# A change to a kernel

A Trainium2 kernel in raw Bass. Each change is traced through the code before it is run; then its result is given, and at the end why.

## The inputs

From the reference program:

~~~python
D_MODEL = 1024
BATCH = 1
SEQ = 1024
DEPTH = 1
DEC_BATCH = 8
DEC_SEQ = 4
PAST_LEN = 8192
PAGE_SIZE = 128
SSM_D_INNER = 1536
SSM_HEAD_DIM = 64
SSM_HEADS = SSM_D_INNER // SSM_HEAD_DIM
SSM_GROUPS = 4
SSM_HEADS_PER_GROUP = SSM_HEADS // SSM_GROUPS
SSM_STATE = 128
SSM_CONV = 4
SSM_CHUNK = 128
SSM_CONV_DIM = SSM_D_INNER + 2 * SSM_GROUPS * SSM_STATE
GM_WIDTH = 512
GM_GROUPS = 4
GM_GROUP_DIM = GM_WIDTH // GM_GROUPS
GM_CHUNK = 128
IN_DIM = SSM_D_INNER + SSM_CONV_DIM + SSM_HEADS + 2 * GM_WIDTH
MEM_LEN = 256
MEM_HEADS = 4
MEM_HEAD_DIM = D_MODEL // MEM_HEADS
MOE_GROUPS = 4
MOE_EXPERTS_PER_GROUP = 4
MOE_EXPERTS = MOE_GROUPS * MOE_EXPERTS_PER_GROUP
MOE_TOP_K = 2
MOE_D_FF = 512
MOE_BLOCK = 128
NORM_EPS = 1e-6
kernel_name = 'hybrid_ssd_gmlp_hmoe_decode_step'
~~~

The reference program's inputs, by name, type and shape:

~~~text
x_prompt: float32 [1, 1024, 1024]
x_sample: float32 [8, 4, 1024]
mem_prompt: float32 [1, 256, 1024]
state_ssm: float32 [1, 8, 24, 64, 128]
state_conv: float32 [1, 8, 3, 2560]
cache_mem_k: float32 [1, 8, 256, 4, 256]
cache_mem_v: float32 [1, 8, 256, 4, 256]
norm_mix: float32 [1, 1024]
w_in: float32 [1, 1024, 5144]
conv_w: float32 [1, 4, 2560]
conv_b: float32 [1, 2560]
dt_bias: float32 [1, 24]
a_log: float32 [1, 24]
d_skip: float32 [1, 24]
ssm_norm: float32 [1, 1536]
w_a_proj: float32 [1, 1536, 1024]
gm_ln_g: float32 [1, 512]
gm_ln_b: float32 [1, 512]
gm_ws: float32 [1, 4, 128, 128]
gm_bs: float32 [1, 4, 128]
w_b_proj: float32 [1, 512, 1024]
w_gate: float32 [1, 1024, 2048]
b_gate: float32 [1, 2048]
w_out: float32 [1, 1024, 1024]
norm_mem: float32 [1, 1024]
norm_memkv: float32 [1, 1024]
w_mem_q: float32 [1, 1024, 1024]
w_mem_k: float32 [1, 1024, 1024]
w_mem_v: float32 [1, 1024, 1024]
w_mem_o: float32 [1, 1024, 1024]
norm_ffn: float32 [1, 1024]
w_router_group: float32 [1, 1024, 4]
b_router_group: float32 [1, 4]
w_router_expert: float32 [1, 1024, 16]
b_router_expert: float32 [1, 4, 4]
w_expert_gate: float32 [1, 16, 1024, 512]
w_expert_up: float32 [1, 16, 1024, 512]
w_expert_down: float32 [1, 16, 512, 1024]
norm_final: float32 [1024]
~~~

## The kernel

This version passes the check below. Parts that the changes do not touch are left out, as marked.

~~~python
from contextlib import ExitStack
import numpy as np
import concourse.bass as bass
import concourse.mybir as mybir
from concourse.alu_op_type import AluOpType as ALU
ACT = mybir.ActivationFunctionType
AX = mybir.AxisListType.X
F32 = mybir.dt.float32
I32 = mybir.dt.int32
U32 = mybir.dt.uint32
F32R = mybir.dt.float32r
P = 128
BANK = 512
D = 1024
SEQ = 1024
NB, LS = 8, 4
NS = NB * LS
T = SEQ + NS
NC = SEQ // P
NT = NC + 1
# ... lines 21 to 34 left out
NE = NG * EPG
FF = 512
FK = FF // P
EPS = 1e-6
# ... lines 39 to 47 left out
    def __init__(self, eng, sem, base=0):
        self.eng, self.sem, self.base, self.n = eng, sem, base, 0
# ... lines 50 to 60 left out
        self.ctx = ExitStack()
        self.names, self.sems, self.n_out = [], [], 0
    def sb(self, name, shape, dt=F32, ctx=None):
        if name in self.names:
            name = f"{name}_{len(self.names)}"
        self.names.append(name)
        return (ctx or self.ctx).enter_context(self.nc.sbuf_tensor(name, list(shape), dt))
# ... lines 68 to 70 left out
    def alias(self, name, shape, at):
        return self.nc.alloc_sbuf_tensor_at(name, list(shape), F32R, offset=at)
    def alias32(self, name, shape, at):
        return self.nc.alloc_sbuf_tensor_at(name, list(shape), F32, offset=at)
# ... lines 75 to 77 left out
    def sem(self, name):
        s = self.nc.alloc_semaphore(name)
        self.sems.append(s)
        return s
    def keep_busy(self, bank, n):
        for _ in range(n):
            self.nc.tensor.matmul(self.psum[:, bank, 0:P], self.ident[:], self.ident[:], start=True, stop=True)
# ... lines 85 to 97 left out
    ps = g.psum
# ... lines 99 to 128 left out
def stage_norm(g, tag, x, gain, dst, tiles, x_dram=None):
    nc, ps = g.nc, g.psum
# ... lines 131 to 135 left out
        ss = g.sb("n_ss", [P, tiles], ctx=ctx)
        ms = g.sb("n_ms", [P, tiles], ctx=ctx)
        rstd = g.sb("n_rstd", [P, tiles], ctx=ctx)
        s_x = g.sem(tag + "_x_loaded")
        s_zero = g.sem(tag + "_x_padded")
        s_sq = g.sem(tag + "_squares")
        s_ms = g.sem(tag + "_means")
# ... lines 143 to 198 left out
    nc.tensor.matmul(out, ah, w_h, start=start, stop=False)
    nc.tensor.matmul(out, ah, w_l, start=False, stop=False)
    return nc.tensor.matmul(out, al, w_h, start=False, stop=stop)
# ... lines 202 to 204 left out
        self.s_w = [g.sem(f"t_w_loaded{i}") for i in range(2)]
        self.w_in = g.d["w_in"][0].rearrange("(k p) n -> p k n", p=P)
    def load(self, sp, q, col):
        sp.dma_start(self.w[:, q], self.w_in[:, :, col]).then_inc(self.s_w[q], 16)
# ... lines 209 to 215 left out
        self.s_x = [g.sem(f"r_x_loaded{i}") for i in range(self.RING)]
# ... lines 217 to 230 left out
        for name, at in VEC.items():
# ... lines 232 to 237 left out
        for dst, name in ((g.dtb[:], "dt_bias"), (g.dskip[:], "d_skip"), (g.lng[:], "gm_ln_g"),
                          (g.lnb[:], "gm_ln_b"), (g.bs[:].rearrange("p g t -> p (g t)"), "gm_bs")):
# ... lines 240 to 242 left out
        src = d["x_prompt"][0][t * P:(t + 1) * P, :] if t < NC else d["x_sample"].rearrange("b t n -> (b t) n")
        sp.dma_start(self.x[0:src.shape[0], q, :], src).then_inc(self.s_x[q], 16)
    def load(self, sp):
        self.load_x(sp, 0)
        sp.dma_start(self.gain, self.g.flat["norm_mix"].partition_broadcast(P)).then_inc(self.s_gain, 16)
        for p in range(DK // 2):
            sp.dma_start(self.w[:, 0, 2 * p:2 * p + 2, :], self.w_in[:, 2 * p:2 * p + 2, COL_V:COL_V + BANK]
                         ).then_inc(self.s_w0[p], 16)
        for t in range(1, self.RING):
            self.load_x(sp, t)
def stage_rows(g, first):
    nc, ps = g.nc, g.psum
# ... lines 255 to 259 left out
    with ExitStack() as ctx:
        wh = g.sb("r_w_high", [P, DK, BANK], F32R, ctx=ctx)
        wl = g.sb("r_w_low", [P, DK, BANK], F32R, ctx=ctx)
# ... lines 263 to 266 left out
        junk = zs[:, 0:2, :].rearrange("p b n -> p (b n)")
# ... lines 268 to 275 left out
        ah, al = g.acs_parts
        s_at, s_ahr, s_alr, s_ast = (g.sem("r_acs_" + n) for n in ("turned", "high", "low", "stored"))
        s_sq, s_ms, s_xr, s_xn, s_tr, s_xz = (g.sem("r_x_" + n) for n in (
            "squared", "mean", "rstd", "normed", "turned", "padded"))
        s_w = [g.sem(f"r_w_loaded{i}") for i in range(2)]
# ... lines 281 to 295 left out
        s_hh, s_hl = g.sem("r_act_high"), g.sem("r_act_low")
        s_wh, s_wl, s_wf = g.sem("r_w_high_ready"), g.sem("r_w_low_ready"), g.sem("r_w_parts_used")
        s_dh, s_dl = g.sem("r_wdt_high_ready"), g.sem("r_wdt_low_ready")
        s_vt, s_stt, s_ve, s_aexp = g.sem("r_vec_turned"), g.sem("r_state_turned"), g.sem("r_vec_read"), g.sem("r_alog_exp")
        s_hr, s_vs = g.sem("r_sample_raw"), g.sem("r_sample_v_stored")
        PW, VB = 4, 5
# ... lines 302 to 475 left out
            def square(t):
                act.wait_ge(first.s_x[t % RING], 16 * (t // RING + 1))
                if t:
                    act.wait_ge(s_sq, t)
                nc.scalar.activation(junk, x[:, t % RING, :], ACT.Square, accum_out=xs[:, t:t + 1]).then_inc(s_sq, 1)
# ... lines 481 to 546 left out
            def normed(t):
                dve.wait_ge(s_xr, t + 1)
                nc.vector.scalar_tensor_tensor(x[:, t % RING, :], x[:, t % RING, :], xs[:, t:t + 1], gr,
                                               ALU.mult, ALU.mult).then_inc(s_xn, 1)
# ... lines 551 to 654 left out
    nc, ps = g.nc, g.psum
# ... lines 656 to 658 left out
        w, s_w = first.w, first.s_w
        wh = g.sb("t_w_high", [P, 2, DK, P], F32R, ctx=ctx)
        wl = g.sb("t_w_low", [P, 2, DK, P], F32R, ctx=ctx)
# ... lines 662 to 670 left out
        s_wh, s_wl = g.sem("t_w_high_ready"), g.sem("t_w_low_ready")
# ... lines 672 to 898 left out
def stage_ssd(g):
    nc, ps = g.nc, g.psum
    hh, hl = g.hT_high, g.hT_low
    w_gate = g.d["w_gate"][0].rearrange("(k p) n -> p k n", p=P)
    XW = R * HD
# ... lines 904 to 922 left out
        y = g.sb("s_y", [P, 2, XW], ctx=ctx)
# ... lines 924 to 926 left out
        junk = g.sb("s_junk", [P, XW], ctx=ctx)
        h = g.sb("s_h", [P, G, XW], ctx=ctx)
        ss = g.sb("s_ss", [P, G], ctx=ctx)
        rs = g.sb("s_rs", [P, G], ctx=ctx)
        wh = g.sb("s_w_high", [P, 2, DK, P], F32R, ctx=ctx)
        wl = g.sb("s_w_low", [P, 2, DK, P], F32R, ctx=ctx)
# ... lines 933 to 935 left out
        s_dl = [g.sem(f"s_sums_loaded{i}") for i in range(2)]
# ... lines 937 to 939 left out
        s_xr, s_e, s_ss, s_yn, s_ye = (g.sem("s_" + x) for x in (
            "x_rows", "exp", "squares", "y_normed", "yT_written"))
        s_mn, s_cbm, s_att, s_y1, s_y2, s_h = (g.sem("s_" + x) for x in (
            "differences_clamped", "cb_masked", "att", "y1", "y2", "h_updated"))
        s_xdd, s_hd, s_y3, s_yz, s_ms, s_rs = (g.sem("s_" + x) for x in (
            "xdd", "h_decayed", "y3", "yz", "mean", "rstd"))
        s_ht, s_ho = g.sem("s_h_turned"), g.sem("s_h_rows_ready")
        s_w = [g.sem(f"s_w_loaded{i}") for i in range(2)]
        s_wh, s_wl = g.sem("s_w_high_ready"), g.sem("s_w_low_ready")
# ... lines 949 to 970 left out
            def load(c, gg):
                x = g.x_scr[c].rearrange("p f t -> p f t")
                sp.dma_start(xin[:, gg, 0:3, :], x[:, 3 * gg:3 * gg + 3, :]).then_inc(s_in[gg], 16)
                sp.dma_start(xin[:, gg, 3:5, :], x[:, XF + gg:CF:G, :]).then_inc(s_in[gg], 16)
# ... lines 975 to 1264 left out
def stage_ssd_sample(g, merge):
    nc, ps, c = g.nc, g.psum, NC
    XW = R * HD
    gain = VEC["ssm_norm"]
    RING, OUTS, PT = 5, 3, 3
    h_in = g.d["state_ssm"][0].rearrange("b (h e) p n -> h (e p) b n", e=P // HD)
    h_out = g.out["ssm_s"].rearrange("b (f p) n -> f p b n", p=P)
    XR, BR, XG, CB, AC, TA, YO, YD = 0, 3, 4, 5, 6, 7, 4, 7
# ... lines 1273 to 1296 left out
        junk = g.sb("q_junk", [P, XW], ctx=ctx)
        ss = g.sb("q_ss", [P, 1], ctx=ctx)
# ... lines 1299 to 1312 left out
        s_y, s_sq, s_ms, s_rs, s_yn, s_yt = (g.sem("q_" + x) for x in (
            "y_chain", "squares", "mean", "rstd", "y_normed", "y_turned"))
# ... lines 1315 to 1317 left out
            def load(u):
                sp.dma_start(h0[:, u % RING], h_in[u]).then_inc(s_h0[u % RING], 16)
# ... lines 1320 to 1522 left out
class MergeIn:
    KT = XF + GMF
    KS = (slice(XF, KT), slice(0, XF))
    def __init__(self, g, at):
        self.g, self.at = g, at
        self.w = g.alias32("m_w", [P, self.KT, P], at)
        self.s_w = [g.sem(f"m_w_loaded{i}") for i in range(2)]
        self.s_yb = [g.sem(f"q_prompt_y_loaded{i}") for i in range(3)]
        self.s_ho = [g.sem(f"q_h_stored{i}") for i in range(3)]
        self.src = [g.d[n][0].rearrange("(k p) n -> p k n", p=P) for n in ("w_b_proj", "w_a_proj")]
    def load(self, sp, f, q):
        sp.dma_start(self.w[:, self.KS[q]], self.src[q][:, :, bass.ds(f * P, P)]).then_inc(self.s_w[q], 16)
def stage_merge(g, first, query_w):
    nc, ps, d = g.nc, g.psum, g.d
    yh, yl = g.y_parts
    uh, ul = g.u_parts
    KT, KS = first.KT, first.KS
# ... lines 1540 to 1542 left out
        wh = g.sb("m_w_high", [P, KT, P], F32R, ctx=ctx)
        wl = g.sb("m_w_low", [P, KT, P], F32R, ctx=ctx)
        gt = g.sb("m_gates", [P, 2, T], ctx=ctx)
        mo = g.sb("m_out", [P, 2, T], ctx=ctx)
        s_w, s_yb, s_ho = first.s_w, first.s_yb, first.s_ho
# ... lines 1548 to 1550 left out
        s_wh, s_wl = g.sem("m_w_high_ready"), g.sem("m_w_low_ready")
# ... lines 1552 to 1671 left out
def stage_out_query(g, x, x_dram, w, qT, qT_at, kv_at, mem):
    nc, ps, d = g.nc, g.psum, g.d
    wv = d["w_out"][0].rearrange("(k p) n -> p k n", p=P)
    wq = d["w_mem_q"][0].rearrange("(k p) n -> p k n", p=P)
    PW, AP_, MB, TB = 4, 3, 4, 6
    TPP = NT // AP_
    QC = P // NS
    with ExitStack() as ctx:
        wh = g.alias("v_w_high", [P, DK, BANK], qT_at + DK * BANK * 4)
        wl = g.alias("v_w_low", [P, DK, BANK], kv_at)
        act_T, al = g.R1T, g.R1_low
        ah = g.sb("v_act_high", [P, DK, T], F32R, ctx=ctx)
        xn = g.sb("v_xn", [P, 2, D], ctx=ctx)
        gr = g.sb("v_gain", [P, D], ctx=ctx)
        ss = g.sb("v_squares", [P, NT], ctx=ctx)
# ... lines 1687 to 1690 left out
        s_w = [[g.sem(f"v_w_loaded{j}_{p}") for p in range(PW)] for j in range(2)]
        s_x, s_gr = g.sem("v_x_loaded"), g.sem("v_gain_loaded")
# ... lines 1693 to 1695 left out
        s_z, s_az, s_mm, s_ad, s_ah, s_al, s_wh, s_wl, s_wf = (g.sem("v_" + n) for n in (
            "x_padded", "act_padded", "product", "added", "act_high", "act_low", "w_high", "w_low", "w_parts_used"))
        s_sq, s_ms, s_rs, s_xn, s_tr, s_hh, s_hl = (g.sem("v_" + n) for n in (
            "squared", "mean", "rstd", "normed", "turned", "h_high", "h_low"))
# ... lines 1700 to 1841 left out
            def square(c):
                act.wait_ge(s_ad, order(1, c) + 1)
                if c >= 2:
                    act.wait_ge(s_tr, c - 1)
                nc.scalar.activation(xn[:, c % 2, :], x[:, c, :], ACT.Square, accum_out=ss[:, c:c + 1]).then_inc(s_sq, 1)
            def h_high(c):
                act.wait_ge(s_tr, c + 1)
                nc.scalar.activation(ah[:, :, cols(c)], turned(c), ACT.Copy).then_inc(s_hh, 1)
# ... lines 1850 to 1904 left out
            def normed(c):
                dve.wait_ge(s_rs, c + 1)
                nc.vector.scalar_tensor_tensor(xn[:, c % 2, :], x[:, c, :], ss[:, c:c + 1], gr[:],
                                               ALU.mult, ALU.mult).then_inc(s_xn, 1)
# ... lines 1909 to 1954 left out
        self.rows = g.alias32("km_rows", [P, MT, D], rows_at)
# ... lines 1956 to 1958 left out
        self.s_gr, self.s_w = g.sem("k_gain_loaded"), g.sem("k_first_w_loaded")
        self.s_sq, self.s_ms, self.s_rs, self.s_xn = (g.sem("k_" + x) for x in ("squared", "mean", "rstd", "normed"))
    def load(self, sp):
        d = self.g.d
        for t in range(MT):
            sp.dma_start(self.rows[:, t, :], d["mem_prompt"][0][t * P:(t + 1) * P, :]).then_inc(self.s_mem[t], 16)
        sp.dma_start(self.gain, self.g.flat["norm_memkv"].partition_broadcast(P)).then_inc(self.s_gr, 16)
        wk = d["w_mem_k"][0].rearrange("(k p) n -> p k n", p=P)
        for p in range(self.EARLY):
            sp.dma_start(self.w[:, p], wk[:, 2 * p:2 * p + 2, 0:BANK]).then_inc(self.s_w, 16)
def stage_memory(g, kT, vr, first):
    nc, ps, d = g.nc, g.psum, g.d
    wkv = [d[n][0].rearrange("(k p) n -> p k n", p=P) for n in ("w_mem_k", "w_mem_v")]
    KT, PB, RING, PW = 0, 4, 4, 4
# ... lines 1973 to 2019 left out
            def product(n):
                j, t = n // MT, n % MT
                pe.wait_ge(s_ml, min(n + 1, MT))
                if n >= 4:
                    pe.wait_ge(s_ev, n - 3)
                for k in range(DK):
                    if t == 0 and k % 2 == 0:
                        pe.wait_ge(s_wl, PW * j + k // 2 + 1)
                    mm = matmul3(nc, ps[:, PB + n % 4, :], mh[:, k, t * P:(t + 1) * P], ml_[:, k, t * P:(t + 1) * P],
                                 wh[:, j % 2, k, :], wl[:, j % 2, k, :], k == 0, k == DK - 1)
                mm.then_inc(s_mm, 1)
# ... lines 2031 to 2094 left out
def stage_attention(g, qT, kT, vr, oT, mem_o):
# ... lines 2096 to 2100 left out
    with ExitStack() as ctx:
# ... lines 2102 to 2125 left out
            def load(ring, src, n, sem):
                sp.dma_start(ring[:, n % 2], src[n].rearrange("(t p) n -> p t n", p=P)).then_inc(sem[n % 2], 16)
# ... lines 2128 to 2235 left out
        def _(act):
            def exp(m):
                for i in range(2):
# ... lines 2239 to 2241 left out
                    nc.scalar.activation(pr[:, m % 2, i, :], ps[:, S + m % 2, i * ML:(i + 1) * ML], ACT.Exp,
                                         bias=nb[:, m % 2, i:i + 1], scale=SCALE,
                                         accum_out=sm[:, m % 2, i:i + 1]).then_inc(s_e, 1)
# ... lines 2245 to 2254 left out
            def sample_exp(n):
                act.wait_ge(t_nb, n + 1)
                nc.scalar.activation(prs[:], ps[:, SS, 0:ML], ACT.Exp, bias=st[:, 1:2], scale=SCALE,
                                     accum_out=st[:, 2:3]).then_inc(t_e, 1)
# ... lines 2259 to 2270 left out
        def _(dve):
# ... lines 2272 to 2277 left out
            def normed(m):
                q = m % 2
                dve.wait_ge(s_e, 2 * m + 2)
                nc.vector.reciprocal(ri[:, q, :], sm[:, q, :]).then_inc(s_ri, 1)
                dve.wait_ge(s_ri, m + 1)
                nc.vector.tensor_tensor(pr[:, q], pr[:, q], last(ri[:, q, :], ML), ALU.mult).then_inc(s_pn, 1)
# ... lines 2284 to 2332 left out
def stage_o_router(g, act_T, w, x, m):
    nc, ps, d = g.nc, g.psum, g.d
    NR = NG + NE
    PW, MB, TQ, LG, PR, CN, TB = 4, 4, 4, 6, 7, 0, 1
# ... lines 2337 to 2341 left out
    with ExitStack() as ctx:
        wh = g.sb("o_w_high", [P, DK, BANK], F32R, ctx=ctx)
        wl = g.sb("o_w_low", [P, DK, BANK], F32R, ctx=ctx)
        ah = g.sb("o_act_high", [P, DK, TP], F32R, ctx=ctx)
        al = g.R1_low
# ... lines 2347 to 2349 left out
        ss = g.sb("o_ss", [P, NT], ctx=ctx)
# ... lines 2351 to 2375 left out
        dst = g.sb("o_dest", [P, 2, NT], ctx=ctx)
# ... lines 2377 to 2392 left out
        s_gr, s_w, s_xst = g.sem("o_gain_loaded"), g.sem("o_w_loaded"), [g.sem(f"o_xg_stored{i}") for i in range(2)]
        s_res = [g.sem(f"o_residual_stored{i}") for i in range(NT)]
        s_mm, s_ad, s_ah, s_al, s_wh, s_wl, s_wf = (g.sem("o_" + n) for n in (
            "product", "added", "act_high", "act_low", "w_high", "w_low", "w_parts_used"))
        s_sq, s_ms, s_rstd, s_xg = g.sem("o_squares"), g.sem("o_means"), g.sem("o_rstd_ready"), g.sem("o_xg_ready")
        s_tr, s_ha, s_hd, s_lt = g.sem("o_turned"), g.sem("o_hT_even"), g.sem("o_hT_odd"), g.sem("o_tile_logits")
        s_c, s_c2, s_v, s_x, s_p, s_pr, s_tb, s_oh = (g.sem("o_" + n) for n in (
# ... lines 2400 to 2456 left out
        def _(pe):
# ... lines 2458 to 2465 left out
            def product(j, c):
# ... lines 2467 to 2540 left out
        def _(act):
# ... lines 2542 to 2549 left out
            def square(t):
                act.wait_ge(s_ad, NT + t + 1)
                if t >= 2:
                    act.wait_ge(s_tr, t - 1)
                    act.wait_ge(s_xst[t % 2], 16 * (t // 2))
                nc.scalar.activation(xg[:, t % 2, :], x[:, t, :], ACT.Square, accum_out=ss[:, t:t + 1]).then_inc(s_sq, 1)
# ... lines 2556 to 2578 left out
        def _(dve):
# ... lines 2580 to 2598 left out
            def normed(t):
                dve.wait_ge(s_rstd, t + 1)
                nc.vector.scalar_tensor_tensor(xg[:, t % 2, :], x[:, t, :], ss[:, t:t + 1], gr[:],
                                               ALU.mult, ALU.mult).then_inc(s_xg, 1)
# ... lines 2603 to 2728 left out
PC = DK * FF // 2
PIECES = 6
GU = 4
DW = PIECES - GU
def place_pieces(g):
# ... lines 2734 to 2736 left out
    g.pieces = g.big[:, 0:PIECES * PC].rearrange("p (q n) -> p q n", n=PC)
    g.s_piece = [g.sem(f"e_piece_loaded{i}") for i in range(PIECES)]
    def load_piece(sp, e, p):
        half, kt = p % 2, (DK, DK, FK)[p // 2] // 2
        src = weights[p // 2][e][:, half * kt:(half + 1) * kt, :]
        sp.dma_start(g.pieces[:, p, :].rearrange("p (k n) -> p k n", k=kt), src).then_inc(g.s_piece[p], 16)
    g.load_piece = load_piece
# ... lines 2744 to 2750 stand in the diff
        wl = g.sb("e_w_low", [P, PIECES, PC], F32R, ctx=ctx)
        tab = m.tab
        idx = g.sb("e_idx", [P, 1], U32, ctx=ctx)
        rows = g.sb("e_rows", [P, 1], U32, ctx=ctx)
        xb = g.sb("e_x", [P, D], ctx=ctx)
        xh = g.sb("e_xT_high", [P, DK, P], F32R, ctx=ctx)
        xl = g.sb("e_xT_low", [P, DK, P], F32R, ctx=ctx)
        sg = g.sb("e_silu", [P, FF], ctx=ctx)
        hh = g.sb("e_h", [P, FF], ctx=ctx)
        hth = g.sb("e_hT_high", [P, FK, P], F32R, ctx=ctx)
        htl = g.sb("e_hT_low", [P, FK, P], F32R, ctx=ctx)
        ob = g.sb("e_out", [P, D], ctx=ctx)
# ... lines 2763 to 2783 stand in the diff
        s_x = g.sem("e_x_gathered")
        s_wh, s_wl, s_dh, s_dl, s_xt, s_xh, s_xl, s_g, s_u, s_sg, s_h, s_ht, s_hh, s_hl, s_dn, s_oc, s_o, s_of = (
            g.sem("e_" + x) for x in (
                "w_high", "w_low", "down_high", "down_low", "x_turned", "x_high", "x_low", "gate", "up", "silu",
                "h", "h_turned", "h_high", "h_low", "down", "out_copied", "out_stored", "out_free"))
        block = ctx.enter_context(nc.Block("experts"))
        def rows_of(c):
            return P if c < NC else NS
        def start(eng, e):
            return eng.value_load(m.start[0:1, bass.ds(e, 1)], min_val=0, max_val=NBLK)
        def more(eng, e):
            return eng.value_load(m.more[0:1, bass.ds(e, 1)], min_val=0, max_val=NBLK)
# ... lines 2796 to 2813 stand in the diff
                for p in pieces:
                    if p < GU:
                        sp.wait_ge(s_wl, (e - 1) * GU + p + 1)
                    else:
                        sp.wait_ge(s_dl, (e - 1) * DW + p - GU + 1)
                    g.load_piece(sp, e, p)
            load(1, range(GU))
# ... lines 2821 to 2837 stand in the diff
                pool.wait_ge(s_xt, b + 1)
                pool.sem_inc(s_go, 1)
                nc.gpsimd.tensor_copy(idx[:], tab[:, bass.ds(b, 1)]).then_inc(s_ix, 1)
                pool.wait_ge(s_ix, b + 1)
                pool.sem_inc(s_go, 1)
                nc.gpsimd.indirect_dma_start(
                    out=xb[:], out_offset=None, in_=g.h_scr,
                    in_offset=bass.IndirectOffsetOnAxis(ap=idx[:, 0:1], axis=0)).then_inc(s_x, 16)
            def finish(b):
# ... lines 2847 to 2851 left out
                nc.gpsimd.indirect_dma_start(
                    out=g.res_scr, out_offset=bass.IndirectOffsetOnAxis(ap=rows[:, 0:1], axis=0),
                    in_=ob[:], in_offset=None, compute_op=ALU.add).then_inc(s_o, 16)
                pool.wait_ge(s_o, b * 16 + 16)
                pool.sem_inc(s_of, 1)
            for b in range(3):
# ... lines 2858 to 2915 stand in the diff
            pe.sem_inc(s_xt, 1)
            def turn(b):
                pe.wait_ge(s_x, b * 16 + 16)
                pe.wait_ge(s_xl, b)
                for k in range(DK):
# ... lines 2921 to 2933 stand in the diff
                return mm
            def hidden(e, b):
                pe.wait_ge(s_xl, b + 1)
                pe.wait_ge(s_sg, b)
                product(GA, xh, xl, 0, DK, FF, 0, lambda i: pe.wait_ge(s_wl, e * GU + 1 + i)).then_inc(s_g, 1)
                pe.wait_ge(s_h, b)
                product(UP, xh, xl, 2, DK, FF, 0, lambda i: pe.wait_ge(s_wl, e * GU + 3 + i)).then_inc(s_u, 1)
                turn(b + 1)
            def down(e, b):
                pe.wait_ge(s_hl, b + 1)
                pe.wait_ge(s_oc, b)
# ... lines 2945 to 2979 stand in the diff
                return nc.scalar.activation(dst, src, ACT.Copy)
            def turned(b):
                act.wait_ge(s_xt, b + 2)
                act.wait_ge(s_u, b)
                copy_(xh[:].rearrange("p k t -> p (k t)"), flat(ps[:, X:X + 2, :])).then_inc(s_xh, 1)
# ... lines 2985 to 2990 left out
            def silu(b):
                act.wait_ge(s_g, b + 1)
                act.wait_ge(s_h, b)
                nc.scalar.activation(sg[:], ps[:, GA, :], ACT.Silu).then_inc(s_sg, 1)
            def h_high(b):
                act.wait_ge(s_ht, b + 1)
                act.wait_ge(s_dn, b)
                copy_(hth[:].rearrange("p k t -> p (k t)"), ps[:, HT, :]).then_inc(s_hh, 1)
            def down_parts(e):
# ... lines 3000 to 3029 stand in the diff
                if not final:
                    high(e + 1, 0)
                    high(e + 1, 1)
                turned(b + 1)
# ... lines 3034 to 3048 stand in the diff
            high(0, 1)
# ... lines 3050 to 3056 stand in the diff
                dve.wait_ge(s_xh, b + 1)
                nc.vector.tensor_tensor(xl[:].rearrange("p k t -> p (k t)"), flat(ps[:, X:X + 2, :]),
                                        xh[:].bitcast(F32).rearrange("p k t -> p (k t)"), ALU.subtract).then_inc(s_xl, 1)
            def low(e, p):
                dve.wait_ge(s_wh, e * GU + p + 1)
                nc.vector.tensor_tensor(wl[:, p, :], raw[:, p, :], wh[:, p, :].bitcast(F32),
# ... lines 3063 to 3068 left out
            def h_low(b):
                dve.wait_ge(s_hh, b + 1)
                nc.vector.tensor_tensor(htl[:].rearrange("p k t -> p (k t)"), ps[:, HT, :],
                                        hth[:].bitcast(F32).rearrange("p k t -> p (k t)"), ALU.subtract).then_inc(s_hl, 1)
            def down_parts(e):
                for p in range(GU, PIECES):
# ... lines 3075 to 3086 stand in the diff
                    low(e + 1, 1)
                gated(b)
                turned(b + 1)
# ... lines 3090 to 3124 stand in the diff
        self.row = g.sb("row", [P, NBLK + 1], ctx=ctx)
        self.tw = g.sb("tw", [P, NBLK + 2], ctx=ctx)
        self.start = g.sb("start", [P, NE], I32, ctx=ctx)
        self.more = g.sb("more", [P, NE], I32, ctx=ctx)
def build(nc, d, out, stages=99):
    g = Prog(nc, d, out, stages)
    flat = {}
# ... lines 3132 to 3144 left out
    g.res_scr = nc.dram_tensor("res_scr", [T + P, D], F32, kind="Internal").ap()
# ... lines 3146 to 3275 left out
~~~

## The check

Each version is built for the chip and then run in the instruction-level simulator with its race detector on. The run must end, and the outputs must be finite and agree with the reference within bounds. A version can fail by a data race, a semaphore race, a deadlock, NaN or inf, wrong values, a read of memory that it has not written, or a refusal by the build. The simulator fills memory that was never written with NaN and refuses most reads of bytes that still belong to an earlier tile.

## Change 1, to the kernel above

~~~diff
--- before.py
+++ after.py
@@ -2744,7 +2744,7 @@
 FAR = 65536.0
 def stage_experts(g, m):
     nc, ps, d = g.nc, g.psum, g.d
-    X, GA, UP, HT, DN = 0, 2, 3, 4, 5
+    X, GA, UP, HT, DN, SPREAD = 0, 2, 3, 4, 5, 7
     with ExitStack() as ctx:
         raw, s_w = g.pieces, g.s_piece
         wh = g.sb("e_w_high", [P, PIECES, PC], F32R, ctx=ctx)
@@ -2763,21 +2763,35 @@
         far = g.sb("e_sample_rows", [P, NBLK + 1], ctx=ctx)
         row_s = g.sb("e_sample_row", [P, NBLK + 1], U32, ctx=ctx)
         free = [g.big[:, i * D:(i + 1) * D] for i in range(2 * NT)]
-        held = GU * PC // D
+        held = DW * PC // D
         kept = PIECES * PC // D
-        x = free[kept:] + free[0:NT - (2 * NT - kept)]
-        gf, rr, r1, ly = free[held - 4:held]
-        junk = g.sb("e_y_squares", [P, 2, D], ctx=ctx)
-        ss = g.sb("e_squares", [P, NT + 2], ctx=ctx)
-        rows0, idx_s, idx_s1 = (g.sb("e_" + n, [P, 1], U32, ctx=ctx) for n in ("rows_last", "idx_sample", "idx_sample_before"))
+        raw_l = g.big[:, 0:DW * PC].rearrange("p (q n) -> p q n", n=PC)
+        wl_l = g.alias("e_last_down_low", [P, DW, PC], g.big_at)
+        wh_l = g.alias("e_last_down_high", [P, DW, PC], g.big_at + kept * D * 4)
+        x = free[kept + held:] + free[held:kept]
+        x, gf = x[0:NT], x[NT]
+        order = [NC] + list(range(NC))
+        groups = (order[0:2], order[2:5], order[5:8], order[8:9])
+        rr, r1 = (g.sb("e_" + n, [P, D], ctx=ctx) for n in ("last_rows", "before_rows"))
+        ss = g.sb("e_squares", [P, NT + 3], ctx=ctx)
+        rows0, rows1, idx_s, idx_s1 = (g.sb("e_" + n, [P, 1], U32, ctx=ctx) for n in (
+            "rows_last", "rows_before", "idx_sample", "idx_sample_before"))
+        to_p, to_s = (g.sb("e_" + n, [P, 1], U32, ctx=ctx) for n in ("before_to_prompt", "before_to_sample"))
+        row_l, row_b, far_b, tw_l, both = (g.sb("e_" + n, [P, 1], ctx=ctx) for n in (
+            "row_last", "row_before", "sample_row_before", "weight_last", "in_both"))
+        diag = g.sb("e_rows_diagonal", [P, P], ctx=ctx)
+        same = g.sb("e_same_row", [P, P], ctx=ctx)
         s_far, s_main, s_gf, s_rr = (g.sem("e_" + n) for n in ("sample_rows", "others_added", "gain_loaded", "last_rows_gathered"))
         s_l = [g.sem(f"e_x_loaded{i}") for i in range(NT)]
-        s_fo = g.sem("e_y_stored")
+        s_fs, s_fo = g.sem("e_y_sample_stored"), g.sem("e_y_stored")
         s_ss, s_ms, s_rs, s_y = (g.sem("e_y_" + n) for n in ("squares", "mean", "rstd", "ready"))
-        s_last, s_la, s_lx = (g.sem("e_last_" + n) for n in ("out", "added", "indices"))
-        s_r1 = g.sem("e_before_rows_gathered")
-        s_lss, s_lms, s_lrs, s_ly, s_lo = ([g.sem(f"e_{w}_{n}") for w in ("before", "last")] for n in (
-            "squares", "mean", "rstd", "ready", "stored"))
+        s_lx, s_dg, s_rt, s_sm, s_to = (g.sem("e_" + n) for n in (
+            "last_indices", "rows_diagonal", "rows_spread", "same_rows", "before_targets"))
+        s_d0, s_ob0, s_ov, s_rp, s_fin, s_fss = (g.sem("e_last_" + n) for n in (
+            "down_half", "before_half", "shared", "rows_ready", "sum", "sum_squares"))
+        s_r1, s_r1a, s_bss = g.sem("e_before_rows_gathered"), g.sem("e_before_added"), g.sem("e_before_squares")
+        s_lms, s_lrs, s_ly, s_lo = ([g.sem(f"e_{w}_{n}") for w in ("before", "last")] for n in (
+            "mean", "rstd", "ready", "stored"))
         s_ix = g.sem("e_idx_ready")
         s_rw = g.sem("e_rows_ready")
         s_go = g.sem("e_waited")
@@ -2796,18 +2810,23 @@
         def within(b):
             return nc.s_assert_within(b, 0, NBLK - 2, skip_runtime_bounds_check_because=(
                 "an expert's blocks are at most its slots over 128 and one more, NBLK - 1 in all"))
-        def each_block(eng, plain, last_of):
+        def each_block(eng, plain, last_of, at_last):
             def expert(e, final):
                 first, n = start(eng, e), more(eng, e)
                 with eng.If(n > 0):
                     with eng.Fori(0, n) as i:
-                        plain(e, i, within(first + i))
+                        plain(e, i, within(first + i), final)
                 last_of(e, n, within(first + n), final)
             with eng.Fori(0, NE - 1) as e:
                 expert(e, False)
+            at_last()
             expert(NE - 1, True)
         def flat(ap):
             return ap.rearrange("p b t -> p (b t)")
+        def spans(i):
+            cols = [c for c in groups[i] if c < NC]
+            return [(cols[0], cols[-1] + 1, P)] + [(NC, NT, NS)] * (NC in groups[i])
+        rstds = [sum(len(spans(q)) for q in range(i + 1)) for i, q in enumerate(groups) for _ in q]
         @block.sync
         def _(sp):
             def load(e, pieces):
@@ -2821,17 +2840,23 @@
             with sp.Fori(0, NE - 2) as e:
                 load(e + 2, range(GU))
                 load(e + 1, range(GU, PIECES))
-            load(NE - 1, range(GU, PIECES))
+            down_w = d["w_expert_down"][0].rearrange("e (k p) n -> e p k n", p=P)[NE - 1]
+            for i in range(DW):
+                sp.wait_ge(s_wl, (NE - 1) * GU + i + 1)
+                sp.dma_start(raw_l[:, i, :].rearrange("p (k n) -> p k n", n=D),
+                             down_w[:, i * (FK // 2):(i + 1) * (FK // 2), :]).then_inc(s_w[GU + i], 16)
             sp.wait_ge(s_wl, NE * GU)
+            sp.wait_ge(s_dl, (NE - 1) * DW)
             sp.dma_start(gf, g.flat["norm_final"].partition_broadcast(P)).then_inc(s_gf, 16)
             sp.wait_ge(s_main, 1)
-            for c in range(NT):
+            for c in order:
                 sp.dma_start(x[c][0:rows_of(c)], g.res_scr[c * P:c * P + rows_of(c), :]).then_inc(s_l[c], 16)
-            for c in range(NT):
-                sp.wait_ge(s_y, c + 1)
+            for i, c in enumerate(order):
+                sp.wait_ge(s_y, i + 1)
                 dst = g.out["y_p"][c * P:(c + 1) * P, :] if c < NC else g.out["y_s"]
-                sp.dma_start(dst, x[c][0:rows_of(c)]).then_inc(s_fo, 16)
-            sp.wait_ge(s_fo, 16 * NT)
+                sp.dma_start(dst, x[c][0:rows_of(c)]).then_inc(s_fo if c < NC else s_fs, 16)
+            sp.wait_ge(s_fs, 16)
+            sp.wait_ge(s_fo, 16 * NC)
         @block.gpsimd
         def _(pool):
             def gather(b):
@@ -2858,58 +2883,70 @@
                 gather(b)
             nb = within(start(pool, NE - 1) + more(pool, NE - 1))
             before = within(nb - 1)
+            pool.wait_ge(s_far, 3)
+            for dst, src, b in ((row_l, m.row, nb), (row_b, m.row, before), (far_b, far, before), (tw_l, m.tw, within(nb + 1)),
+                                (rows0, tab, nb), (rows1, tab, before), (idx_s, row_s, nb)):
+                nc.gpsimd.tensor_copy(dst[:], src[:, bass.ds(b, 1)]).then_inc(s_lx, 1)
+            pool.wait_ge(s_lx, 7)
+            nc.gpsimd.tensor_scalar(diag[:], g.ident[:], row_l[:, 0:1], None, ALU.mult).then_inc(s_dg, 1)
             with pool.Fori(0, before) as b:
                 gather(b + 3)
                 finish(b)
             pool.sem_inc(s_main, 1)
-            gather(nb + 2)
+            nc.gpsimd.indirect_dma_start(
+                out=rr[:], out_offset=None, in_=g.res_scr,
+                in_offset=bass.IndirectOffsetOnAxis(ap=rows0[:, 0:1], axis=0)).then_inc(s_rr, 16)
+            nc.gpsimd.indirect_dma_start(
+                out=r1[:], out_offset=None, in_=g.res_scr,
+                in_offset=bass.IndirectOffsetOnAxis(ap=rows1[:, 0:1], axis=0)).then_inc(s_r1, 16)
+            def factors(i):
+                for c, (lo, hi, n) in enumerate(spans(i)):
+                    s = ss[0:n, lo:hi]
+                    pool.wait_ge(s_ss, sum(len(q) for q in groups[0:i + 1]))
+                    nc.gpsimd.tensor_scalar(s, s, 1.0 / D, EPS, ALU.mult, ALU.add).then_inc(s_ms, 1)
+                for c, (lo, hi, n) in enumerate(spans(i)):
+                    s = ss[0:n, lo:hi]
+                    pool.wait_ge(s_ms, sum(len(spans(q)) for q in range(i + 1)))
+                    nc.gpsimd.tensor_tensor(s, s, g.mhalf[0:n, 0:hi - lo], ALU.pow).then_inc(s_rs, 1)
+            def factor(i):
+                s = ss[:, NT + i:NT + i + 1]
+                nc.gpsimd.tensor_scalar(s, s, 1.0 / D, EPS, ALU.mult, ALU.add).then_inc(s_lms[i], 1)
+                pool.wait_ge(s_lms[i], 1 + i)
+                nc.gpsimd.tensor_tensor(s, s, g.mhalf[:, 0:1], ALU.pow).then_inc(s_lrs[i], 1)
+            def to_prompt(i, row, src):
+                nc.gpsimd.indirect_dma_start(
+                    out=g.out["y_p"], out_offset=bass.IndirectOffsetOnAxis(ap=row[:, 0:1], axis=0),
+                    in_=src[:], in_offset=None, bounds_check=SEQ - 1, oob_is_err=False).then_inc(s_lo[i], 16)
+            def to_sample(i, row, src):
+                nc.gpsimd.indirect_dma_start(
+                    out=g.out["y_s"], out_offset=bass.IndirectOffsetOnAxis(ap=row[:, 0:1], axis=0),
+                    in_=src[:], in_offset=None, bounds_check=NS - 1, oob_is_err=False).then_inc(s_lo[i], 16)
+            factors(0)
+            pool.wait_ge(s_r1, 16)
             pool.wait_ge(s_oc, nb)
             pool.sem_inc(s_go, 1)
-            nc.gpsimd.tensor_copy(rows[:], tab[:, bass.ds(before, 1)]).then_inc(s_lx, 1)
-            nc.gpsimd.tensor_copy(rows0[:], tab[:, bass.ds(nb, 1)]).then_inc(s_lx, 1)
-            pool.wait_ge(s_far, 3)
-            nc.gpsimd.tensor_copy(idx_s1[:], row_s[:, bass.ds(before, 1)]).then_inc(s_lx, 1)
-            nc.gpsimd.tensor_copy(idx_s[:], row_s[:, bass.ds(nb, 1)]).then_inc(s_lx, 1)
-            pool.wait_ge(s_lx, 4)
-            for c in range(NT):
-                pool.wait_ge(s_l[c], 16)
-            nc.gpsimd.indirect_dma_start(
-                out=g.res_scr, out_offset=bass.IndirectOffsetOnAxis(ap=rows[:, 0:1], axis=0),
-                in_=ob[:], in_offset=None, compute_op=ALU.add).then_inc(s_o, 16)
-            def scaled(c, n, squares, mean, rstd, at):
-                pool.wait_ge(squares, at + 1)
-                nc.gpsimd.tensor_scalar(ss[0:n, c:c + 1], ss[0:n, c:c + 1], 1.0 / D, EPS, ALU.mult, ALU.add).then_inc(mean, 1)
-                pool.wait_ge(mean, at + 1)
-                nc.gpsimd.tensor_tensor(ss[0:n, c:c + 1], ss[0:n, c:c + 1], g.mhalf[0:n, 0:1], ALU.pow).then_inc(rstd, 1)
-            def written(i, row, row_in_sample, src):
-                pool.wait_ge(s_ly[i], 1)
-                nc.gpsimd.indirect_dma_start(
-                    out=g.out["y_p"], out_offset=bass.IndirectOffsetOnAxis(ap=row[:, 0:1], axis=0),
-                    in_=src, in_offset=None, bounds_check=SEQ - 1, oob_is_err=False).then_inc(s_lo[i], 16)
-                nc.gpsimd.indirect_dma_start(
-                    out=g.out["y_s"], out_offset=bass.IndirectOffsetOnAxis(ap=row_in_sample[:, 0:1], axis=0),
-                    in_=src, in_offset=None, bounds_check=NS - 1, oob_is_err=False).then_inc(s_lo[i], 16)
-                pool.wait_ge(s_lo[i], 32)
-            pool.wait_ge(s_ss, NT)
-            nc.gpsimd.tensor_scalar(ss[:, 0:NC], ss[:, 0:NC], 1.0 / D, EPS, ALU.mult, ALU.add).then_inc(s_ms, 1)
-            nc.gpsimd.tensor_scalar(ss[0:NS, NC:NT], ss[0:NS, NC:NT], 1.0 / D, EPS, ALU.mult, ALU.add).then_inc(s_ms, 1)
-            pool.wait_ge(s_ms, 2)
-            nc.gpsimd.tensor_tensor(ss[:, 0:NC], ss[:, 0:NC], g.mhalf[:, 0:NC], ALU.pow).then_inc(s_rs, 1)
-            nc.gpsimd.tensor_tensor(ss[0:NS, NC:NT], ss[0:NS, NC:NT], g.mhalf[0:NS, 0:1], ALU.pow).then_inc(s_rs, 1)
-            pool.wait_ge(s_o, nb * 16)
-            pool.sem_inc(s_of, 1)
-            nc.gpsimd.indirect_dma_start(
-                out=r1, out_offset=None, in_=g.res_scr,
-                in_offset=bass.IndirectOffsetOnAxis(ap=rows[:, 0:1], axis=0)).then_inc(s_r1, 16)
-            nc.gpsimd.indirect_dma_start(
-                out=rr, out_offset=None, in_=g.res_scr,
-                in_offset=bass.IndirectOffsetOnAxis(ap=rows0[:, 0:1], axis=0)).then_inc(s_rr, 16)
-            for i in range(2):
-                scaled(NT + i, P, s_lss[i], s_lms[i], s_lrs[i], 0)
-            pool.wait_ge(s_fo, 16 * NT)
-            written(0, rows, idx_s1, r1)
-            written(1, rows0, idx_s, ly)
-            pool.wait_ge(s_x, nb * 16 + 48)
+            nc.gpsimd.tensor_tensor(r1[:], r1[:], ob[:], ALU.add).then_inc(s_r1a, 1)
+            factors(1)
+            pool.wait_ge(s_bss, 1)
+            factor(0)
+            factors(2)
+            factors(3)
+            pool.wait_ge(s_fss, 2)
+            nc.gpsimd.tensor_tensor(ss[:, NT + 1:NT + 2], ss[:, NT + 1:NT + 2], ss[:, NT + 2:NT + 3], ALU.add).then_inc(s_lms[1], 1)
+            pool.wait_ge(s_lms[1], 1)
+            factor(1)
+            pool.wait_ge(s_to, 2)
+            pool.wait_ge(s_fs, 16)
+            pool.wait_ge(s_ly[0], 1)
+            to_sample(0, to_s, r1)
+            pool.wait_ge(s_ly[1], 1)
+            to_sample(1, idx_s, rr)
+            pool.wait_ge(s_fo, 16 * NC)
+            to_prompt(0, to_p, r1)
+            to_prompt(1, rows0, rr)
+            pool.wait_ge(s_lo[0], 32)
+            pool.wait_ge(s_lo[1], 32)
+            pool.wait_ge(s_x, nb * 16 + 32)
             pool.sem_inc(s_go, 1)
         @block.tensor
         def _(pe):
@@ -2921,13 +2958,13 @@
                     tr = nc.tensor.transpose(ps[:, X + k // 4, (k % 4) * P:(k % 4 + 1) * P],
                                              xb[:, k * P:(k + 1) * P], g.ident[:])
                 tr.then_inc(s_xt, 1)
-            def product(bank, ah, al, p, kt, n, col, split):
+            def product(bank, ah, al, p, kt, n, col, split, w=(wh, wl)):
                 for k in range(kt):
                     half = k // (kt // 2)
                     if k % (kt // 2) == 0:
                         split(half)
                     q, at = p + half, (k % (kt // 2)) * n + col
-                    w_h, w_l = wh[:, q, at:at + BANK], wl[:, q, at:at + BANK]
+                    w_h, w_l = (t[:, q, at:at + BANK] for t in w)
                     nc.tensor.matmul(ps[:, bank, :], ah[:, k, :], w_h, start=(k == 0), stop=False)
                     nc.tensor.matmul(ps[:, bank, :], ah[:, k, :], w_l, start=False, stop=False)
                     mm = nc.tensor.matmul(ps[:, bank, :], al[:, k, :], w_h, start=False, stop=(k == kt - 1))
@@ -2945,35 +2982,67 @@
                 for j in range(2):
                     mm = product(DN + j, hth, htl, 4, FK, D, j * BANK,
                                  lambda i: pe.wait_ge(s_dl, e * DW + 1 + i))
+                    if j == 0:
+                        mm.then_inc(s_d0, 1)
                 mm.then_inc(s_dn, 1)
+            def last_down_half(j):
+                mm = product(DN + j, hth, htl, 0, FK, D, j * BANK,
+                             lambda i: pe.wait_ge(s_dl, (NE - 1) * DW + 1 + i), (wh_l, wl_l))
+                mm.then_inc(s_d0 if j == 0 else s_dn, 1)
+            def last_down(b):
+                pe.wait_ge(s_hl, b + 1)
+                pe.wait_ge(s_oc, b)
+                for j in range(2):
+                    last_down_half(j)
+            def shared(b, j):
+                if j == 0:
+                    pe.wait_ge(s_xl, b + 2)
+                    pe.wait_ge(s_ob0, 1)
+                else:
+                    pe.wait_ge(s_oc, b)
+                nc.tensor.matmul(ps[:, X + j, :], same[:], ob[:, j * BANK:(j + 1) * BANK], start=True, stop=True).then_inc(s_ov, 1)
             def turn_h(b):
                 pe.wait_ge(s_h, b + 1)
                 pe.wait_ge(s_hl, b)
                 for k in range(FK):
                     tr = nc.tensor.transpose(ps[:, HT, k * P:(k + 1) * P], hh[:, k * P:(k + 1) * P], g.ident[:])
                 tr.then_inc(s_ht, 1)
-            def others(e, first):
+            def others(e, first, down_of):
                 n = more(pe, e)
                 with pe.If(n > 0):
                     with pe.Fori(0, n) as i:
                         b = within(first + i)
                         hidden(e, b + 1)
-                        down(e, b)
+                        down_of(b)
                         turn_h(b + 1)
             g.keep_busy(UP, 23)
             turn(0)
             g.keep_busy(UP, 6)
             hidden(0, 0)
+            pe.wait_ge(s_dg, 1)
+            nc.tensor.matmul(ps[:, SPREAD, 0:P], g.ones[:], diag[:], start=True, stop=True).then_inc(s_rt, 1)
             turn_h(0)
-            others(0, 0)
-            with pe.Fori(0, NE - 1) as e:
+            others(0, 0, lambda b: down(0, b))
+            with pe.Fori(0, NE - 2) as e:
                 b = within(start(pe, e) + more(pe, e))
                 hidden(e + 1, b + 1)
                 down(e, b)
                 turn_h(b + 1)
-                others(e + 1, b + 1)
-            g.keep_busy(UP, 28)
-            down(NE - 1, within(start(pe, NE - 1) + more(pe, NE - 1)))
+                others(e + 1, b + 1, lambda b: down(e + 1, b))
+            b = within(start(pe, NE - 2) + more(pe, NE - 2))
+            hidden(NE - 1, b + 1)
+            down(NE - 2, b)
+            turn_h(b + 1)
+            others(NE - 1, b + 1, last_down)
+            nb = within(start(pe, NE - 1) + more(pe, NE - 1))
+            pe.wait_ge(s_sm, 1)
+            shared(nb, 0)
+            g.keep_busy(SPREAD, 6)
+            pe.wait_ge(s_hl, nb + 1)
+            pe.wait_ge(s_oc, nb)
+            last_down_half(0)
+            shared(nb, 1)
+            last_down_half(1)
         @block.scalar
         def _(act):
             def copy_(dst, src):
@@ -3000,30 +3069,46 @@
                 act.wait_ge(s_dn, start(act, e))
                 high_down(e, 4)
                 high_down(e, 5)
-            def out(n, done):
+            def out(n):
                 act.wait_ge(s_dn, n)
                 act.wait_ge(s_of, n)
                 nc.scalar.activation(ob[:], flat(ps[:, DN:DN + 2, :]), ACT.Copy,
+                                     scale=m.tw[:, bass.ds(n, 1)]).then_inc(s_oc, 1)
+            def out_half(n, j, halves, done):
+                act.wait_ge(halves, n)
+                act.wait_ge(s_of, n)
+                nc.scalar.activation(ob[:, j * BANK:(j + 1) * BANK], ps[:, DN + j, :], ACT.Copy,
                                      scale=m.tw[:, bass.ds(n, 1)]).then_inc(done, 1)
-            def square(c):
+            junk = (flat(ps[:, GA:GA + 2, :]), xb[:])
+            def square(i, b):
+                c = order[i]
                 n = rows_of(c)
                 act.wait_ge(s_l[c], 16)
-                if c >= 2:
-                    act.wait_ge(s_ss, c - 1)
-                nc.scalar.activation(junk[0:n, c % 2, :], x[c][0:n], ACT.Square, accum_out=ss[0:n, c:c + 1]).then_inc(s_ss, 1)
+                if i == 0:
+                    act.wait_ge(s_h, b + 1)
+                if i >= 2:
+                    act.wait_ge(s_ss, i - 1)
+                nc.scalar.activation(junk[i % 2][0:n], x[c][0:n], ACT.Square, accum_out=ss[0:n, c:c + 1]).then_inc(s_ss, 1)
             def last_squares():
-                act.wait_ge(s_r1, 16)
+                act.wait_ge(s_r1a, 1)
                 act.wait_ge(s_ss, NT)
-                nc.scalar.activation(junk[:, 0, :], r1, ACT.Square, accum_out=ss[:, NT:NT + 1]).then_inc(s_lss[0], 1)
-                act.wait_ge(s_la, 1)
-                nc.scalar.activation(junk[:, 1, :], ob[:], ACT.Square, accum_out=ss[:, NT + 1:NT + 2]).then_inc(s_lss[1], 1)
-            def plain(e, i, b):
+                nc.scalar.activation(junk[1], r1[:], ACT.Square, accum_out=ss[:, NT:NT + 1]).then_inc(s_bss, 1)
+                for j in range(2):
+                    act.wait_ge(s_fin, j + 1)
+                    nc.scalar.activation(junk[0][:, j * BANK:(j + 1) * BANK], rr[:, j * BANK:(j + 1) * BANK], ACT.Square,
+                                         accum_out=ss[:, NT + 1 + j:NT + 2 + j]).then_inc(s_fss, 1)
+            def last_high():
+                for i in range(DW):
+                    act.wait_ge(s_w[GU + i], NE * 16)
+                    copy_(wh_l[:, i, :], raw_l[:, i, :]).then_inc(s_dh, 1)
+            def plain(e, i, b, final):
                 silu(b)
                 turned(b + 1)
                 with act.If(b > 0):
-                    out(b, s_oc)
-                with act.If(i < 1):
-                    down_parts(e)
+                    out(b)
+                if not final:
+                    with act.If(i < 1):
+                        down_parts(e)
                 h_high(b)
             def last_of(e, n, b, final):
                 silu(b)
@@ -3034,15 +3119,20 @@
                 if not final:
                     high(e + 1, 2)
                     high(e + 1, 3)
-                with act.If(b > 0):
-                    out(b, s_oc)
-                with act.If(n < 1):
-                    down_parts(e)
-                h_high(b)
-                if final:
-                    for c in range(NT):
-                        square(c)
-                    out(b + 1, s_last)
+                if not final:
+                    with act.If(b > 0):
+                        out(b)
+                    with act.If(n < 1):
+                        down_parts(e)
+                    h_high(b)
+                else:
+                    for i in range(2):
+                        square(i, b)
+                    out_half(b, 0, s_d0, s_ob0)
+                    out_half(b, 1, s_dn, s_oc)
+                    h_high(b)
+                    for i in range(2, NT):
+                        square(i, b)
                     last_squares()
             act.sem_inc(s_of, 1)
             high(0, 0)
@@ -3050,7 +3140,7 @@
             turned(0)
             high(0, 2)
             high(0, 3)
-            each_block(act, plain, last_of)
+            each_block(act, plain, last_of, last_high)
         @block.vector
         def _(dve):
             def turned(b):
@@ -3075,12 +3165,18 @@
                     dve.wait_ge(s_dh, e * DW + p - GU + 1)
                     nc.vector.tensor_tensor(wl[:, p, :], raw[:, p, :], wh[:, p, :].bitcast(F32),
                                             ALU.subtract).then_inc(s_dl, 1)
-            def plain(e, i, b):
+            def plain(e, i, b, final):
                 gated(b)
                 turned(b + 1)
-                with dve.If(i < 1):
-                    down_parts(e)
+                if not final:
+                    with dve.If(i < 1):
+                        down_parts(e)
                 h_low(b)
+            def last_low():
+                for i in range(DW):
+                    dve.wait_ge(s_dh, (NE - 1) * DW + i + 1)
+                    nc.vector.tensor_tensor(wl_l[:, i, :], raw_l[:, i, :], wh_l[:, i, :].bitcast(F32),
+                                            ALU.subtract).then_inc(s_dl, 1)
             def last_of(e, n, b, final):
                 if not final:
                     low(e + 1, 0)
@@ -3090,35 +3186,68 @@
                 if not final:
                     low(e + 1, 2)
                     low(e + 1, 3)
-                with dve.If(n < 1):
-                    down_parts(e)
+                if not final:
+                    with dve.If(n < 1):
+                        down_parts(e)
                 h_low(b)
+            def same_rows():
+                dve.wait_ge(s_rt, 1)
+                nc.vector.tensor_scalar(same[:], ps[:, SPREAD, 0:P], row_b[:, 0:1], None, ALU.is_equal).then_inc(s_sm, 1)
+                dve.wait_ge(s_sm, 1)
+                nc.vector.tensor_reduce(both[:], same[:], AX, ALU.add).then_inc(s_sm, 1)
+                dve.wait_ge(s_sm, 2)
+                nc.vector.scalar_tensor_tensor(to_p[:], both[:], FAR, row_b[:], ALU.mult, ALU.add).then_inc(s_to, 1)
+                nc.vector.scalar_tensor_tensor(to_s[:], both[:], FAR, far_b[:], ALU.mult, ALU.add).then_inc(s_to, 1)
+            def at_last():
+                last_low()
+                same_rows()
             nc.vector.tensor_scalar(far[:], m.row[:], float(SEQ), FAR, ALU.is_lt, ALU.mult).then_inc(s_far, 1)
             dve.wait_ge(s_far, 1)
-            nc.vector.tensor_tensor(far[:], far[:], m.row[:], ALU.add).then_inc(s_far, 1)
+            nc.vector.scalar_tensor_tensor(far[:], m.row[:], -float(SEQ), far[:], ALU.add, ALU.add).then_inc(s_far, 1)
             dve.wait_ge(s_far, 2)
-            nc.vector.tensor_scalar(row_s[:], far[:], -float(SEQ), None, ALU.add).then_inc(s_far, 1)
+            nc.vector.tensor_copy(row_s[:], far[:]).then_inc(s_far, 1)
             low(0, 0)
             low(0, 1)
             turned(0)
             low(0, 2)
             low(0, 3)
-            each_block(dve, plain, last_of)
-            def normed(c):
+            each_block(dve, plain, last_of, at_last)
+            def normed(i):
+                c = order[i]
                 n = rows_of(c)
-                dve.wait_ge(s_rs, 1 if c < NC else 2)
+                dve.wait_ge(s_rs, rstds[i])
                 nc.vector.scalar_tensor_tensor(x[c][0:n], x[c][0:n], ss[0:n, c:c + 1], gf[0:n],
                                                ALU.mult, ALU.mult).then_inc(s_y, 1)
+            def rows_ready(j):
+                h = slice(j * BANK, (j + 1) * BANK)
+                if j == 0:
+                    dve.wait_ge(s_rr, 16)
+                dve.wait_ge(s_ov, j + 1)
+                nc.vector.tensor_tensor(rr[:, h], rr[:, h], ps[:, X + j, :], ALU.add).then_inc(s_rp, 1)
+            def summed(j, n):
+                h = slice(j * BANK, (j + 1) * BANK)
+                if j == 0:
+                    dve.wait_ge(s_d0, n)
+                else:
+                    dve.wait_ge(s_dn, n)
+                dve.wait_ge(s_rp, j + 1)
+                nc.vector.scalar_tensor_tensor(rr[:, h], ps[:, DN + j, :], tw_l[:, 0:1], rr[:, h],
+                                               ALU.mult, ALU.add).then_inc(s_fin, 1)
+            blocks = start(dve, NE - 1) + more(dve, NE - 1) + 1
             dve.wait_ge(s_gf, 16)
-            for c in range(NT):
-                normed(c)
-            dve.wait_ge(s_last, 1)
-            dve.wait_ge(s_rr, 16)
-            nc.vector.tensor_tensor(ob[:], ob[:], rr, ALU.add).then_inc(s_la, 1)
-            dve.wait_ge(s_lrs[0], 1)
-            nc.vector.scalar_tensor_tensor(r1, r1, ss[:, NT:NT + 1], gf, ALU.mult, ALU.mult).then_inc(s_ly[0], 1)
-            dve.wait_ge(s_lrs[1], 1)
-            nc.vector.scalar_tensor_tensor(ly, ob[:], ss[:, NT + 1:NT + 2], gf, ALU.mult, ALU.mult).then_inc(s_ly[1], 1)
+            for i in range(2):
+                normed(i)
+            rows_ready(0)
+            normed(2)
+            rows_ready(1)
+            summed(0, blocks)
+            normed(3)
+            summed(1, blocks)
+            for i in range(4, NT):
+                normed(i)
+            for i, t in enumerate((r1, rr)):
+                dve.wait_ge(s_lrs[i], 1)
+                nc.vector.scalar_tensor_tensor(t[:], t[:], ss[:, NT + i:NT + i + 1], gf, ALU.mult, ALU.mult).then_inc(s_ly[i], 1)
 class Tables:
     def __init__(self, g, ctx):
         self.tab = g.sb("tab", [P, NBLK + 1], U32, ctx=ctx)
~~~

### Trace

1. Hunks in order.
- Setup: `SPREAD` = bank 7. `held` = DW\*PC//D = 4, `kept` = 12. New aliases `raw_l`, `wl_l`, `wh_l`; new order of `x` and `gf`; `rr`, `r1` become own tiles; new small tiles and semaphores; SBUF `junk` removed.
- `each_block` gets `at_last`; `spans` and `rstds` are added.
- SP: the last expert's down weights go to `raw_l`; the waits and the store order change.
- Pool: index copies come early, the last accumulate goes, factors go by group, scatters are reordered.
- PE: `s_d0`, `last_down_half`, `shared`, a spread matmul.
- ACT: `out_half`, squares into banks 2-3 and `xb`, `last_high`.
- DVE: `last_low`, `same_rows`, `rows_ready`, `summed`.

2. Do the aliases overlap live data? `big` has 18 slots of 1024 columns. `raw_l` and `wl_l` are slots 0-3 (pieces 0, 1) and `wh_l` is 12-15. `x` is slots 16, 17, 4..10 and `gf` is 11. Pieces 2 and 3 are released by `sp.wait_ge(s_wl, NE * GU)`, and 4 and 5 by `s_dl, (NE - 1) * DW`. Piece i takes the new load only after low(NE-1, i). `wl_l` sits exactly on `raw_l`, so the subtract is in place, element for element, after ACT's read (`s_dh`). PE reads `wh_l`/`wl_l` with q = 0, 1 and at most 2\*1024 columns = PC. The layout holds.

3. Who counts `s_w[GU+i]`? Loads for experts 0..14 and then the new one give 16, so `s_w[GU + i], NE * 16` is reachable. Is the 16th increment ordered after ACT's wait for the 15th? The removed load waited for `s_dl` (NE-2)\*DW+i+1, the consumption of expert 14's down piece. The new one waits only for `s_wl` (NE-1)\*GU+i+1. If expert 14 has n > 0, DVE's `down_parts(14)` ran in `plain` at i = 0, ahead of `low(15, 0)`, so the order survives. If n = 0, DVE runs `low(e + 1, 0)` before `with dve.If(n < 1): down_parts(e)`, and ACT likewise. SP can then add to `s_w[4]` while ACT's wait for 15\*16 is open. The Trainium skill's DMA page warns that two DMAs in flight on one semaphore can fill each other's count. This is a real hole on that branch. About 2112 slots over 16 experts is 132 each, so either branch is possible, and the drawn counts are not printed.

4. Gathers: `gather(nb + 2)` is gone. Three at first, then b+3 up to nb+1, make nb+2 gathers, matching `s_x, nb * 16 + 32`. PE's last `turn(nb+1)` needs (nb+2)\*16 and raises `s_xt` to nb+3; ACT's `turned(nb+1)` waits for nb+3. `square(1)` then writes `xb` with no reader or gather left.

5. Squares in PSUM: `square(0)` writes banks 2 and 3 after `s_h, b + 1`, so silu and gated have read both. PE's late `keep_busy` uses bank 7, whose reader is done by `pe.wait_ge(s_sm, 1)`. Slots of `junk` are reused behind `s_ss, i - 1`. The outputs are fp32, legal for ScalarE.

6. The row match: `ones`\*`diag` gives row_l[n] on every partition, so same[k, n] says row_b[k] = row_l[n]. `matmul(same, ob)` adds the before block's row to the last block's matching row. Row numbers are small integers. The shape of `g.ones` and its writer are left out. `rr` is base + shared + tw\*down, and `r1` is base + `ob`; both gathers follow `s_main`, when blocks 0..nb-2 are added. `tw_l` reads column nb+1, as the old `out(b+1)` did.

7. Duplicates: `to_p` = both\*65536 + row_b is out of bounds for a shared row, so only the last block writes it. `far` is row - 1024 for samples and over 65536 - 1024 for prompts, outside NS. Even 128 matches would give only 8.4 million, below 2^24. The two scatters to `y_s` have no wait for the first one's completion between them, but the suppression makes their rows disjoint; so also for `y_p`. The main stores are covered by `s_fs, 16` and `s_fo, 16 * NC`.

8. Counts: spans per group are 2, 1, 1, 1, so `rstds` = [2,2,3,3,3,4,4,4,5]. `factors` waits on `s_ss` 2, 5, 8, 9 and on `s_ms` 2, 3, 4, 5. `s_lms[1]` gets one from the sum and one from the scale, and `factor(1)` waits for 2. `s_lo[i]` gets 32.

9. Banks 5 and 6: every down adds one to `s_d0` and `s_dn`, reaching nb+1 = `blocks`. `out_half(nb, 0)` reads bank 5 while PE may write only bank 6. `last_down_half(0)` waits `s_oc, nb`, after both halves were read. `shared(nb, 0)` waits `s_xl` nb+2, so banks 0 and 1 are read out. Pool reads all of `ob` after `s_oc`; half 0 came earlier on ScalarE, a strict FIFO per the skill's PSUM page.

10. Can the end deadlock? ACT's `square(0)` needs `s_l[8]`, hence `s_main`, hence `finish(nb-2)`, hence `s_oc` = nb-1, already given. `out_half` needs `s_of` = nb: one initial plus nb-1 finishes. PE's `shared` needs `s_ob0`, given before `h_high`, which needs only the earlier `down` and `turn_h`. DVE's `summed(0)` precedes the ACT read of `rr`. Pool's `s_bss` needs squares that depend on no later Pool work. PE's early `s_dg` needs `gather(2)`, which waits for `s_xt` = 3, given by turn(1) in `hidden(0, 0)`. At `last_high`, SP needs low(15, i), done inside the loops. No cycle appears.

11. Operands: Pool touches only SBUF. DVE has one PSUM tensor input in `rows_ready` and `summed`. The 8 KiB of `junk` pays for `rr` and `r1`; growth is about 1 KiB, and the total cannot be formed.

12. Weighing: data flow, counts and banks close. One fault is open, the lost `s_dl` wait on `s_w[GU+i]`, a semaphore race only if expert 14 has a single block. Otherwise the riskiest new access is ACT's write of `xb`, closed by `act.wait_ge(s_xt, b + 2)` in `turned`. The forecast is a narrow pass, with a semaphore race as the main rival.

Verdict before the run: it passes the check (chance of passing: 56 in 100).

### Result

The version failed with a semaphore race.

~~~text
SemaphoreRace: Activation (I-13381) waits for semaphore $105 e_piece_loaded4 >= 240, which can be met by SP (I-12119) (incremented it to 240) and also by SP (I-12131) (incremented it to 256): on hardware the wait may pass after either.
~~~

## Trying a fix

Step 3 found it: Activation I-13381 waits for expert 14's 240 on e_piece_loaded4, and SP I-12131, the new load, reaches 256 unordered after it. The load needs the lost s_dl wait, (NE - 2) * DW + i + 1, for both pieces, so e_piece_loaded5 is mended too.

~~~diff
--- before.py
+++ after.py
@@ -2843,4 +2843,5 @@
             down_w = d["w_expert_down"][0].rearrange("e (k p) n -> e p k n", p=P)[NE - 1]
             for i in range(DW):
+                sp.wait_ge(s_dl, (NE - 2) * DW + i + 1)
                 sp.wait_ge(s_wl, (NE - 1) * GU + i + 1)
                 sp.dma_start(raw_l[:, i, :].rearrange("p (k n) -> p k n", n=D),
~~~

ACT's wait for 240 precedes its copy, that copy's s_dh precedes DVE's subtract, and the subtract's s_dl now precedes the new load; the same holds for the second piece at 30. Expert 14's down parts do not need the new load, so no cycle appears, and no count or space changes. What remains is a hidden second fault: the pairs of scatters to y_s and y_p without a wait for the first one's completion between them, or the PSUM hand-over. A pass is more likely. Chance of passing: 73 in 100.

The patched version passed the check.

The pass confirms that the race on the two down-piece counts is gone and that it hid no second fault that the check finds; the patched version was not run on a chip. The body of `high_down`, with ACT's wait on `s_w` and its `s_dh` increment, is left out: the message shows the wait, and that the increment comes with the copy after it is inferred. The patch cures the fault by restoring the order it names. It gives up an overlap: when expert 14 has n = 0, the new loads now wait for its down subtracts, although `raw_l` itself needs only the `s_wl` waits. The scatter pairs named as a risk passed.

## Why change 1 failed

For a wait for at least a count, an uncounted increment large enough to meet it in a counted one's place is safe only if it is ordered after the wait or after the increments that the wait counted. Before the change, the `s_dl` wait supplied the first order on every branch. On the n = 0 branch the new load has neither.

A chip can be harmed. On that branch SP does not wait for the fifteenth load to land, and the DMA page states that two DMAs in flight on one semaphore can fill each other's count, leaving part of the data stale.

The trace in hindsight. Step 3 had the right waits and the right branch. The fault lies in the weighing. It closed with "the drawn counts are not printed", and step 12 turned that into "a narrow pass".

The printed numbers said more. Step 3's own mean of about 132 slots per expert, against 128 in a block, makes a single-block expert roughly an even chance, and nothing in the printed code excludes one: `with act.If(n < 1):` exists for that case. The trace held no other open fault, so a failure by this race deserved at least equal weight. The lost wait guarded no bytes of the new buffer: the `s_wl` wait frees `raw_l`, and pieces 4 and 5 are other memory. Only the shared count was at stake, which made a semaphore race the exact form of failure. The patched version passed with that order alone restored, so the closing of data flow and banks in steps 2 and 9 held.

To carry over. When a load is moved to a new buffer but keeps its old semaphore, check on every branch, the zero-trip one included, that its increment is still ordered after the consumer's wait for the previous count, or after the increments which that wait counted; an open hole on a branch that the sizes make likely should decide the forecast.
